# A change to a kernel

A Trainium2 kernel in raw Bass. Each change is traced through the code before it is run; then its result is given, and at the end why.

## The inputs

From the reference program:

~~~python
D_MODEL = 1024
BATCH = 1
SEQ = 512
DEPTH = 2
DEC_BATCH = 8
DEC_SEQ = 1
PAST_LEN = 2048
PAGE_SIZE = 128
N_MIXERS = 2
N_HEADS = 8
QK_NOPE_DIM = 128
QK_ROPE_DIM = 64
QK_HEAD_DIM = QK_NOPE_DIM + QK_ROPE_DIM
V_HEAD_DIM = 128
Q_LORA_RANK = D_MODEL // 2
KV_LORA_RANK = D_MODEL // 4
ROPE_THETA = 10000.0
CONV_WIDTH = 3
D_FF = 2816
EPS = 1e-6
Q_BLOCK = 128
ATTN_SCALE = QK_HEAD_DIM ** -0.5
kernel_name = "hybrid_mla_shortconv_macaron_step"
_drawn_inputs = setup_inputs
def setup_inputs(seed: int = 0) -> dict:
    key = jax.random.key(seed)
    ks = iter(jax.random.split(key, 40))
    f32 = jnp.float32
    def w(shape, fan_in):
        return jax.random.normal(next(ks), shape, f32) * (fan_in ** -0.5)
    def gain(shape):
        return 1.0 + 0.05 * jax.random.normal(next(ks), shape, f32)
    n_pages = PAST_LEN // PAGE_SIZE
    n_used = DEC_BATCH * n_pages
    n_pool = (n_used * 5) // 4
    x_prompt = jax.random.normal(next(ks), (BATCH, SEQ, D_MODEL), f32)
    x_sample = jax.random.normal(next(ks), (DEC_BATCH, DEC_SEQ, D_MODEL), f32)
    cache_latent = jax.random.normal(next(ks), (n_pool, PAGE_SIZE, KV_LORA_RANK), f32)
    cache_krope = jax.random.normal(next(ks), (n_pool, PAGE_SIZE, QK_ROPE_DIM), f32)
    state_conv = jax.random.normal(next(ks), (DEC_BATCH, CONV_WIDTH - 1, D_MODEL), f32)
    page_table = jax.random.permutation(next(ks), n_pool)[:n_used].reshape(DEC_BATCH, n_pages).astype(jnp.int32)
    return {
        "x_prompt": x_prompt, "x_sample": x_sample,
        "cache_latent": cache_latent, "cache_krope": cache_krope, "state_conv": state_conv,
        "page_table": page_table,
        "norm_ffn1": gain((DEPTH, D_MODEL)),
        "w_ffn1_gate": w((DEPTH, D_MODEL, D_FF), D_MODEL),
        "w_ffn1_up": w((DEPTH, D_MODEL, D_FF), D_MODEL),
        "w_ffn1_down": w((DEPTH, D_FF, D_MODEL), D_FF),
        "norm_mix": gain((DEPTH, D_MODEL)),
        "norm_ffn2": gain((DEPTH, D_MODEL)),
        "w_ffn2_gate": w((DEPTH, D_MODEL, D_FF), D_MODEL),
        "w_ffn2_up": w((DEPTH, D_MODEL, D_FF), D_MODEL),
        "w_ffn2_down": w((DEPTH, D_FF, D_MODEL), D_FF),
        "w_dq": w((D_MODEL, Q_LORA_RANK), D_MODEL),
        "q_a_norm": gain((Q_LORA_RANK,)),
        "w_uq": w((Q_LORA_RANK, N_HEADS, QK_HEAD_DIM), Q_LORA_RANK),
        "w_dkv": w((D_MODEL, KV_LORA_RANK + QK_ROPE_DIM), D_MODEL),
        "kv_a_norm": gain((KV_LORA_RANK,)),
        "q_norm": gain((QK_HEAD_DIM,)),
        "k_norm": gain((QK_HEAD_DIM,)),
        "w_uk": w((KV_LORA_RANK, N_HEADS, QK_NOPE_DIM), KV_LORA_RANK),
        "w_uv": w((KV_LORA_RANK, N_HEADS, V_HEAD_DIM), KV_LORA_RANK),
        "w_o_attn": w((N_HEADS, V_HEAD_DIM, D_MODEL), N_HEADS * V_HEAD_DIM),
        "w_conv_in": w((D_MODEL, 3 * D_MODEL), D_MODEL),
        "conv_w": w((CONV_WIDTH, D_MODEL), CONV_WIDTH),
        "w_conv_out": w((D_MODEL, D_MODEL), D_MODEL),
    }
def setup_inputs(seed=0):
    import zlib
    import numpy as np
    out = dict(_drawn_inputs(seed))
    spreads = {}
    factors = {'q_a_norm': 5.504, 'q_norm': 5.68, 'k_norm': 5.401}
    for name, (base, spread) in spreads.items():
        noise = np.random.default_rng([zlib.crc32(name.encode()), seed]).standard_normal(out[name].shape)
        drawn = base * np.exp(spread * noise) if base else spread * noise
        out[name] = __import__('jax').numpy.asarray(drawn.astype(out[name].dtype))
    for name, factor in factors.items():
        out[name] = (out[name] * factor).astype(out[name].dtype)
    return out
~~~

## The kernel

This version passes the check below. Parts that the changes do not touch are left out, as marked.

~~~python
from contextlib import ExitStack
import numpy as np
import concourse.bass as bass
from concourse import mybir
F32 = mybir.dt.float32
F32R = mybir.dt.float32r
I32 = mybir.dt.int32
ALU = mybir.AluOpType
ACT = mybir.ActivationFunctionType
AX = mybir.AxisListType
P = 128
D = 1024
KD = D // P
SEQ = 512
QT = SEQ // P
DEC = 8
T = SEQ + DEC
# ... lines 18 to 36 left out
THETA = 10000.0
NEG = -1e30
CONV = 3
RAW = 4
UC = 1024
DOWN = (8, 8, NF - 16)
NT = QT + 1
ROW = CL + 2 + ROPE
ONE = CL
# ... lines 46 to 51 stand in the diff
    return P if i < QT else DEC
def cols(t, start, n):
    return t[:, start:start + n] if isinstance(start, int) else t[:, bass.ds(start, n)]
class Unit:
    def __init__(self, base, it=0, step=0):
        assert step % RAW == 0
        self.slot, self.half = base % RAW, base % 2
        self.n = base + step * it
        self.turn = base // RAW + (step // RAW) * it
class Chain:
    def __init__(self, eng, sem):
        self.eng, self.sem, self.n = eng, sem, 0
    def link(self, ins):
        self.n += 1
        ins.then_inc(self.sem, 1)
        self.eng.wait_ge(self.sem, self.n)
def build(nc, a, out, stages=("ffn0", "mla", "ffn1", "ffn2", "conv", "ffn3")):
    ctx = ExitStack()
    with ctx:
        def sb(name, shape, dt=F32, scope=ctx):
            return scope.enter_context(nc.sbuf_tensor(name, shape, dt))
        def sem(name):
            return ctx.enter_context(nc.semaphore(name))
        ps = ctx.enter_context(nc.psum_tensor("ps", [P, 8, 512], F32))
        xT = sb("xT", [P, KD * T])
        raw = sb("raw", [P, RAW, UC])
        w_hi = sb("w_hi", [P, 2, UC], F32R)
        w_lo = sb("w_lo", [P, 2, UC], F32R)
        ident = sb("ident", [P, P])
        ones = sb("ones", [P, P])
        gain = sb("gain", [P, 72])
        acc = sb("acc", [P, T])
        sq = sb("sq", [P, T])
# ... lines 85 to 96 left out
        with ExitStack() as z:
            h_hi = sb("h_hi", [P, KD * T], F32R, z)
            h_lo = sb("h_lo", [P, KD * T], F32R, z)
# ... lines 100 to 105 left out
        with ExitStack() as m:
# ... lines 107 to 109 left out
            silu_t = sb("silu_t", [P, T], F32, m)
            up_t = sb("up_t", [P, T], F32, m)
            hid_t = sb("hid_t", [P, T], F32, m)
# ... lines 113 to 116 left out
        with ExitStack() as m:
            x_nat = sb("x_nat", [P, QT, D], F32, m)
            xs_nat = sb("xs_nat", [DEC, D], F32, m)
            gain_rows = sb("gain_rows", [72, P], F32, m)
# ... lines 121 to 130 left out
        with ExitStack() as m:
# ... lines 132 to 192 left out
            same_head = sb("same_head", [P, H], F32, m)
            qa_hi = sb("qa_hi", [P, KC, DEC, H], F32R, m)
            qa_lo = sb("qa_lo", [P, KC, DEC, H], F32R, m)
            s_new = sb("s_new", [DEC, DEC, H], F32, m)
            mxp = sb("mxp", [P, QT * H], F32, m)
            nb = sb("nb", [P, QT * H], F32, m)
            sums = sb("sums", [P, QT * H], F32, m)
            rs = sb("rs", [P, QT * H], F32, m)
# ... lines 201 to 208 stand in the diff
        gate_scaled, silu_made, up_scaled = sem("gate_scaled"), sem("silu_made"), sem("up_scaled")
        hid_made, hid_hi_made, hid_done = sem("hid_made"), sem("hid_hi_made"), sem("hid_done")
        y_turned, y_copied, y_out = sem("y_turned"), [sem("y_copied_dve"), sem("y_copied_act")], [sem("y_out0"), sem("y_out1")]
        dve_step, act_step, pool_step = sem("dve_step"), sem("act_step"), sem("pool_step")
        stores, rows_out = sem("stores"), sem("rows_out")
        rows_in, wu_in, wuv_in, cq_nat_made, kv_nat_made = (
            sem("rows_in"), sem("wu_in"), sem("wuv_in"), sem("cq_nat_made"), sem("kv_nat_made"))
        cqn_made, latn_made, tv_made, tv_hi_made, tv_lo_made = (
            sem("cqn_made"), sem("latn_made"), sem("tv_made"), sem("tv_hi_made"), sem("tv_lo_made"))
        kr_made, job_read, turned, q_post_made, k_post_made = (
            sem("kr_made"), sem("job_read"), sem("turned"), sem("q_post_made"), sem("k_post_made"))
        rope_made, qsq_made, row_rec, row_root, ksum_made = (
            sem("rope_made"), sem("qsq_made"), sem("row_rec"), sem("row_root"), sem("ksum_made"))
        latnew_made, wuk_turned, wukT_made, qa_heads, kr_turned = (
            sem("latnew_made"), sem("wuk_turned"), sem("wukT_made"), sem("qa_heads"), sem("kr_turned"))
        kr_newT_made, qa_hi_made, qa_made, s_new_raw, s_new_read = (
            sem("kr_newT_made"), sem("qa_hi_made"), sem("qa_made"), sem("s_new_raw"), sem("s_new_read"))
        scores_made, neg_made, exp_made, pn_made, p_turned = (
            sem("scores_made"), sem("neg_made"), sem("exp_made"), sem("pn_made"), sem("p_turned"))
        pt_made, o_made, o_hi_made, o_lo_made, attn_left = (
            sem("pt_made"), sem("o_made"), sem("o_hi_made"), sem("o_lo_made"), sem("attn_left"))
        t_made, lath_made, latl_made, krt_made, k_made = (
            sem("t_made"), sem("lath_made"), sem("latl_made"), sem("krt_made"), sem("k_made"))
        squares_made, scores_copied, kss_made, query_set, krq_made = (
            sem("squares_made"), sem("scores_copied"), sem("kss_made"), sem("query_set"), sem("krq_made"))
        krs_made, kms_made, kinv_made, kroot_made, sc_scaled = (
            sem("krs_made"), sem("kms_made"), sem("kinv_made"), sem("kroot_made"), sem("sc_scaled"))
        mx_made, mxa_made, sc_ready, pr_made, pv_made = (
            sem("mx_made"), sem("mxa_made"), sem("sc_ready"), sem("pr_made"), sem("pv_made"))
        rden_made, ol_made, ol_turned, oT_made, os_made = (
            sem("rden_made"), sem("ol_made"), sem("ol_turned"), sem("oT_made"), sem("os_made"))
        kr_hi_made, kr_lo_made, own_den_made, qr_doubled, qr2_hi_made, same_head_made = (
            sem("kr_hi_made"), sem("kr_lo_made"), sem("own_den_made"), sem("qr_doubled"), sem("qr2_hi_made"),
            sem("same_head_made"))
        os_hi_made, os_lo_made = (
            sem("os_hi_made"), sem("os_lo_made"))
        cache_in = [[sem(f"cache{i}_in{g}") for g in range(PAGES // 4)] for i in range(2)]
        cache_ones = [sem("cache_ones0"), sem("cache_ones1")]
        state_in, state_T, state_copied = sem("state_in"), sem("state_T"), sem("state_copied")
        conv_read, u_made, z_made, zh_made, z_ready = (sem("conv_read"), sem("u_made"), sem("z_made"), sem("zh_made"),
                                                       sem("z_ready"))
        tail_made, tail_T, tails_copied = sem("tail_made"), sem("tail_T"), [sem("tail_copied_act"), sem("tail_copied_dve")]
        gate_w = [a["w_ffn1_gate"][0], a["w_ffn2_gate"][0], a["w_ffn1_gate"][1], a["w_ffn2_gate"][1]]
        up_w = [a["w_ffn1_up"][0], a["w_ffn2_up"][0], a["w_ffn1_up"][1], a["w_ffn2_up"][1]]
        down_w = [a["w_ffn1_down"][0], a["w_ffn2_down"][0], a["w_ffn1_down"][1], a["w_ffn2_down"][1]]
        ALL = ("ffn0", "mla", "ffn1", "ffn2", "conv", "ffn3")
        GAIN = [ALL.index(s) for s in stages]
# ... lines 256 to 271 left out
        def load_unit(sp, un, src, n, shape):
# ... lines 273 to 275 left out
            sp.dma_start(dst, src).then_inc(weights_in[un.slot], 16)
        def split_hi(act, un, n=UC, dst=None):
            act.wait_ge(weights_in[un.slot], 16 * (un.turn + 1))
            if not (isinstance(un.n, int) and un.n < 2):
                act.wait_ge(unit_used, un.n - 1)
            src = raw[:, un.slot, 0:n]
            if dst is not None:
                src = src.rearrange("p (k c) -> p k c", k=KC)
            nc.scalar.copy(w_hi[:, un.half, 0:n] if dst is None else dst, src).then_inc(unit_hi_made, 1)
        def split_lo(dve, un, n=UC, dst=None):
            dve.wait_ge(unit_hi_made, un.n + 1)
            src = raw[:, un.slot, 0:n]
            if dst is None:
                nc.vector.tensor_tensor(w_lo[:, un.half, 0:n], src, w_hi[:, un.half, 0:n],
                                        ALU.subtract).then_inc(unit_lo_made, 1)
            else:
                src = src.rearrange("p (k c) -> p k c", k=KC)
                nc.vector.tensor_tensor(dst[1], src, dst[0], ALU.subtract).then_inc(unit_lo_made, 1)
# ... lines 294 to 305 left out
        def publish_act(act, n, k):
            act.wait_ge(gains_made, 1)
            act.wait_ge(x_ready, KD * n + k + 1)
            nc.scalar.activation(cols(h_hi, k * T, T), cols(xT, k * T, T), ACT.Copy,
                                 scale=cols(gain, KD * GAIN[n] + k, 1)).then_inc(hh_made, 1)
            act.wait_ge(gains_made, 1)
            if not (n == 0 and k == 0):
                act.wait_ge(acc_done, KD * n + k)
            nc.scalar.activation(sq[:], cols(xT, k * T, T), ACT.Square).then_inc(sq_made, 1)
        def publish_dve(dve, n, k):
            dve.wait_ge(hh_made, KD * n + k + 1)
            nc.vector.scalar_tensor_tensor(out=cols(h_lo, k * T, T), in0=cols(xT, k * T, T),
                                           scalar=cols(gain, KD * GAIN[n] + k, 1), in1=cols(h_hi, k * T, T),
                                           op0=ALU.mult, op1=ALU.subtract).then_inc(h_ready, 1)
            dve.wait_ge(sq_made, KD * n + k + 1)
            dve.wait_ge(acc_cleared, n + 1)
            if not (n == 0 and k == 0):
# ... lines 323 to 328 stand in the diff
                                      start=True, stop=True)
            mm.then_inc(stats_made, 1)
        def norm_dve(dve, n):
            r = ROW_USE[n]
            dve.wait_ge(stats_made, n + 1)
            if r:
                dve.wait_ge(inv_made, r)
            nc.vector.memset(acc[:], 0.0).then_inc(acc_cleared, 1)
            nc.vector.tensor_scalar(two(inv[:]), slot(3), 1.0 / D, EPS, ALU.mult, ALU.add).then_inc(ms_made, 1)
            dve.wait_ge(ms_made, r + 1)
            nc.vector.reciprocal(sq[:], inv[:]).then_inc(recip_made, 1)
        def norm_act(act, n):
            r = ROW_USE[n]
            act.wait_ge(recip_made, r + 1)
            nc.scalar.activation(inv[:], sq[:], ACT.Sqrt).then_inc(inv_made, 1)
        def ffn_sp(sp, i, u0):
            gw = gate_w[i].rearrange("(k p) f -> p k f", p=P)
            uw = up_w[i].rearrange("(k p) f -> p k f", p=P)
            dw = down_w[i].rearrange("(k p) d -> p k d", p=P)
            def gate_up(it):
                for j in range(4):
# ... lines 350 to 355 stand in the diff
                gate_up(it)
            with sp.Fori(0, 2) as it:
                for j in range(12):
                    k0 = sum(DOWN[:j % 3])
                    nk = DOWN[j % 3]
                    load_unit(sp, Unit(u0 + 2 * NF + j, it, 12),
                              dw[:, k0:k0 + nk, bass.ds((4 * it + j // 3) * P, P)], nk * P, nk)
        def ffn_pe(pe, i, u0):
            n, f0 = FFN_NORM[i], NF * FFN_AT[i]
            def gate_up(it):
                first = isinstance(it, int)
                for j in range(4):
                    un = Unit(u0 + j, it, 4)
                    pe.wait_ge(unit_lo_made, un.n + 1)
                    if first and j == 0:
                        pe.wait_ge(x_ready, KD * n + 5)
                    if first and j == 3:
                        pe.wait_ge(inv_made, ROW_USE[n] + 1)
                    if not first and j % 2 == 0:
                        pe.wait_ge(hid_done, f0 + 2 * it + j // 2 - 1)
                    for k in range(KD):
                        if first and j == 0:
# ... lines 378 to 384 stand in the diff
                gate_up(it)
            with pe.Fori(0, 2) as it:
                for j in range(12):
                    m, p = j // 3, j % 3
                    un = Unit(u0 + 2 * NF + j, it, 12)
                    pe.wait_ge(unit_lo_made, un.n + 1)
                    if m == 0 and p == 0:
                        pe.wait_ge(hid_done, f0 + NF - 1)
                    if m == 0 and p == 2:
                        pe.wait_ge(hid_done, f0 + NF)
                    if p == 0:
                        pe.wait_ge(x_ready, KD * (n + 1) + 4 * it + m - 3)
# ... lines 397 to 400 left out
        def ffn_act(act, i, u0):
            n, f0 = FFN_NORM[i], NF * FFN_AT[i]
            def gate_up(it):
                for j in range(2):
                    t = f0 + 2 * it + j
                    split_hi(act, Unit(u0 + 2 * j + 2, it, 4))
                    if isinstance(it, int) and it == 0 and j == 0:
                        norm_act(act, n)
                    act.wait_ge(gate_scaled, t + 1)
                    nc.scalar.activation(silu_t[:], gate_t[:], ACT.Silu).then_inc(silu_made, 1)
                    split_hi(act, Unit(u0 + 2 * j + 3, it, 4))
                    act.wait_ge(hid_made, t + 1)
                    nc.scalar.copy(cols(g_hi, (2 * it + j) * T, T), hid_t[:]).then_inc(hid_hi_made, 1)
# ... lines 414 to 429 left out
        def ffn_dve(dve, i, u0):
            n, f0 = FFN_NORM[i], NF * FFN_AT[i]
            def gate_up(it):
                for j in range(2):
# ... lines 434 to 438 left out
                    dve.wait_ge(unit_used, Unit(u0 + 2 * j, it, 4).n + 1)
                    nc.vector.tensor_tensor(two(gate_t[:]), slot(2 * j), two(inv[:]), ALU.mult).then_inc(gate_scaled, 1)
                    split_lo(dve, Unit(u0 + 2 * j + 3, it, 4))
                    dve.wait_ge(unit_used, Unit(u0 + 2 * j + 1, it, 4).n + 1)
                    nc.vector.tensor_tensor(two(up_t[:]), slot(2 * j + 1), two(inv[:]), ALU.mult).then_inc(up_scaled, 1)
# ... lines 444 to 447 left out
                    nc.vector.tensor_tensor(hid_t[:], up_t[:], silu_t[:], ALU.mult).then_inc(hid_made, 1)
                    dve.wait_ge(hid_hi_made, t + 1)
                    nc.vector.tensor_tensor(cols(g_lo, (2 * it + j) * T, T), hid_t[:],
                                            cols(g_hi, (2 * it + j) * T, T), ALU.subtract).then_inc(hid_done, 1)
# ... lines 452 to 454 left out
            def down(it):
                for j in range(12):
# ... lines 457 to 459 left out
                    if j % 3 == 2:
                        m = j // 3
                        k = 4 * it + m
                        dve.wait_ge(unit_used, Unit(u0 + 2 * NF + j, it, 12).n + 1)
                        xk = two(cols(xT, k * T, T))
                        nc.vector.scalar_tensor_tensor(out=xk, in0=slot(m), scalar=0.5, in1=xk,
                                                       op0=ALU.mult, op1=ALU.add).then_inc(x_ready, 1)
# ... lines 467 to 478 left out
        def add_pe(pe, u0, n, mh, ml, operand=None):
            with pe.Fori(0, 2) as it:
                for j in range(4):
                    un = Unit(u0 + j, it, 4)
                    pe.wait_ge(unit_lo_made, un.n + 1)
                    pe.wait_ge(x_ready, KD * n + 4 * it + j - 3)
# ... lines 485 to 489 left out
        def add_act(act, u0, n, publish=True):
# ... lines 491 to 498 left out
        def add_dve(dve, u0, n, publish=True):
            with dve.Fori(0, 2) as it:
                for j in range(4):
                    split_lo(dve, Unit(u0 + j + 2, it, 4))
                    dve.wait_ge(unit_used, Unit(u0 + j, it, 4).n + 1)
                    xk = two(cols(xT, (4 * it + j) * T, T))
                    nc.vector.tensor_tensor(xk, slot(j), xk, ALU.add).then_inc(x_ready, 1)
# ... lines 506 to 520 left out
        def conv_pe(pe, u0):
            n = CONV_NORM
            pe.wait_ge(state_in, 16)
            pe.wait_ge(x_ready, KD * n + 8)
# ... lines 525 to 528 left out
            for j in range(3 * KD):
# ... lines 530 to 537 left out
                for k in range(KD):
                    if j == 0:
                        pe.wait_ge(h_ready, KD * n + k + 1)
# ... lines 541 to 547 left out
            pe.wait_ge(x_ready, KD * (n + 1) + 5)
# ... lines 549 to 553 left out
        def conv_act(act, u0):
            n = CONV_NORM
            def finish_tile(m):
                act.wait_ge(u_made, m + 1)
                nc.scalar.copy(tail[:, m, 0:2], ue[:, m % 2, DEC + SEQ:]).then_inc(tail_made, 1)
                nc.scalar.copy(tail[:, m, 2:], ue[:, m % 2, 0:DEC]).then_inc(tail_made, 1)
                act.wait_ge(z_made, m + 1)
                nc.scalar.copy(z_hi[:, m * T:(m + 1) * T], cz[:]).then_inc(zh_made, 1)
# ... lines 562 to 570 left out
            nc.scalar.copy(tail_nat[:, 0:512], ps[0:2 + DEC, 0, :]).then_inc(tails_copied[0], 1)
# ... lines 572 to 575 left out
        def conv_dve(dve, u0, step):
# ... lines 577 to 581 left out
            def finish_tile(m):
                dve.wait_ge(zh_made, m + 1)
                nc.vector.tensor_tensor(z_lo[:, m * T:(m + 1) * T], cz[:], z_hi[:, m * T:(m + 1) * T],
                                        ALU.subtract).then_inc(z_ready, 1)
                dve.wait_ge(z_ready, m + 1)
            for j in range(3 * KD):
# ... lines 588 to 602 left out
                nc.vector.tensor_tensor(two(cg[:]), gb, two(inv[:]), ALU.mult).then_inc(conv_read, 1)
                if m >= 2:
                    dve.wait_ge(tail_made, 2 * (m - 1))
                step.link(nc.vector.tensor_tensor(us[:, 0:DEC], cb[:, 0:DEC], inv[:, 0:DEC], ALU.mult))
                nc.vector.tensor_tensor(us[:, DEC + 2:], cb[:, DEC:], inv[:, DEC:], ALU.mult).then_inc(u_made, 1)
                dve.wait_ge(u_made, m + 1)
                past = stT[:, m, :].rearrange("p (b j) -> p j b", j=2)
                step.link(nc.vector.tensor_scalar(cy[:, 0:DEC], past[:, 0, :], w[0], None, ALU.mult))
                step.link(nc.vector.tensor_scalar(cy[:, DEC:], us[:, DEC:DEC + SEQ], w[0], None, ALU.mult))
                step.link(nc.vector.scalar_tensor_tensor(out=cy[:, 0:DEC], in0=past[:, 1, :], scalar=w[1],
                                                         in1=cy[:, 0:DEC], op0=ALU.mult, op1=ALU.add))
                step.link(nc.vector.scalar_tensor_tensor(out=cy[:, DEC:], in0=us[:, DEC + 1:DEC + 1 + SEQ], scalar=w[1],
                                                         in1=cy[:, DEC:], op0=ALU.mult, op1=ALU.add))
                step.link(nc.vector.scalar_tensor_tensor(out=cy[:, 0:DEC], in0=us[:, 0:DEC], scalar=w[2],
                                                         in1=cy[:, 0:DEC], op0=ALU.mult, op1=ALU.add))
                step.link(nc.vector.scalar_tensor_tensor(out=cy[:, DEC:], in0=us[:, DEC + 2:], scalar=w[2],
                                                         in1=cy[:, DEC:], op0=ALU.mult, op1=ALU.add))
                dve.wait_ge(conv_read, m + 1)
                nc.vector.tensor_tensor(cz[:], cy[:], cg[:], ALU.mult).then_inc(z_made, 1)
# ... lines 622 to 628 left out
        CQ, KV, UQ, UK, UV, WO = 0, 4, 8, 14, 16, 18
        J_K = 3 * NT
        J_Q = J_K + 2 * NT
        J_V = J_Q + 2
        J_QT = J_V + 2 * QT
        J_KT = J_QT + 3 * QT
        J_END = J_KT + 3 * QT
        rx, rcq, rlat, krss = 2, 5, 8, 9
# ... lines 637 to 642 stand in the diff
            return 2 + job - J_QT + 1
        def mla_sp(sp, u0):
            n = MLA_NORM
            dq, dkv = (a[w].rearrange("(k p) c -> p k c", p=P) for w in ("w_dq", "w_dkv"))
            uq = a["w_uq"].rearrange("(k p) h d -> p k (h d)", p=P)
            for j in range(4):
                load_unit(sp, Unit(u0 + CQ + j), dq[:, 2 * j:2 * j + 2, :], UC, 2)
            sp.wait_ge(x_ready, KD * (n + 1))
            for dst, src in ((q_row, a["q_a_norm"]), (kv_row, a["kv_a_norm"]), (gk_row, a["k_norm"]), (gqk, a["q_norm"])):
# ... lines 652 to 654 left out
            for j in range(4):
                load_unit(sp, Unit(u0 + KV + j), dkv[:, 2 * j:2 * j + 2, :], 2 * (CL + ROPE), 2)
            sp.dma_start(wu_raw[:], wuk_src).then_inc(wu_in, 16)
            for j in range(6):
                g, k = j // 2, 2 * (j % 2)
                load_unit(sp, Unit(u0 + UQ + j), uq[:, k:k + 2, g * 512:(g + 1) * 512], UC, 2)
            for g in range(2):
                load_unit(sp, Unit(u0 + UK + g), wuk_src[:, :, g * 512:(g + 1) * 512], UC, KC)
            for g in range(2):
                load_unit(sp, Unit(u0 + UV + g), wuv_src[:, :, g * 512:(g + 1) * 512], UC, KC)
# ... lines 665 to 670 left out
            def sequence(b, s, used=None):
                cache = (cache0, cache1)[s]
                for p in range(PAGES):
                    row = a["page_table"][b:b + 1, p:p + 1] if isinstance(b, int) else a["page_table"][bass.ds(b, 1), p:p + 1]
# ... lines 675 to 697 left out
        def mla_pe(pe, u0):
            n = MLA_NORM
            pe.wait_ge(x_ready, KD * n + 7)
            for u in range(4):
                un = Unit(u0 + CQ + u)
                pe.wait_ge(unit_lo_made, un.n + 1)
                pe.wait_ge(h_ready, KD * n + 2 * u + 2)
# ... lines 705 to 711 left out
                if u == 0:
                    pe.wait_ge(acc_done, KD * (n + 1))
# ... lines 714 to 817 left out
        def absorb_pe(pe):
# ... lines 819 to 836 left out
            nc.tensor.transpose(ps[0:ROPE, 4, 0:DEC], kr[0:DEC, QT, :], ident[0:DEC, 0:DEC]).then_inc(kr_turned, 1)
# ... lines 838 to 846 left out
        def absorb_act(act):
            for h in range(H):
# ... lines 849 to 851 left out
                nc.scalar.copy(wukT[:, h % 2, :], ps[:, 1 + h % 2, 0:CL]).then_inc(wukT_made, 1)
            act.wait_ge(kr_turned, 1)
            nc.scalar.copy(kr_newT[:], ps[0:ROPE, 4, 0:DEC]).then_inc(kr_newT_made, 1)
            act.wait_ge(qa_heads, H)
            for c in range(KC):
                src = ps[:, 0, c * H * DEC:(c + 1) * H * DEC].rearrange("p (h b) -> p h b", h=H)
                nc.scalar.copy(qa_hi[:, c].rearrange("p b h -> p h b"), src).then_inc(qa_hi_made, 1)
        def absorb_dve(dve, step):
# ... lines 860 to 876 left out
            nc.vector.tensor_tensor(s_new[:], s_new[:], own[:], ALU.add).then_inc(s_new_read, 1)
# ... lines 878 to 911 left out
        def prompt_act(act):
            for s in range(QT * H + 3):
                if s < QT * H:
# ... lines 915 to 919 left out
                    nc.scalar.activation(pn[:, s % 2, 0:nk], ps[:, i, 0:nk], ACT.Exp, bias=nb[:, s:s + 1],
                                         scale=qs[:, i, h:h + 1], accum_out=sums[:, s:s + 1]).then_inc(exp_made, 1)
# ... lines 922 to 932 left out
        def head_hi(act, h):
            act.wait_ge(o_made, h + 1)
            nc.scalar.copy(hv_hi[:, h, DEC:], ps[:, 6 + h % 2, :]).then_inc(o_hi_made, 1)
        def head_lo(dve, h):
            dve.wait_ge(o_hi_made, h + 1)
            nc.vector.tensor_tensor(hv_lo[:, h, DEC:], ps[:, 6 + h % 2, :], hv_hi[:, h, DEC:], ALU.subtract).then_inc(o_lo_made, 1)
        def prompt_dve(dve, step):
            for s in range(QT * H + 1):
                if s < QT * H:
# ... lines 942 to 946 left out
                    nc.vector.scalar_tensor_tensor(out=nb[:, s:s + 1], in0=mxp[:, s:s + 1], scalar=-1.0,
                                                   in1=qs[:, i, h:h + 1], op0=ALU.mult, op1=ALU.mult).then_inc(neg_made, 1)
                if s >= 1:
# ... lines 950 to 953 left out
                    nc.vector.tensor_scalar(pn[:, e % 2, 0:nk], pn[:, e % 2, 0:nk], rs[:, e:e + 1], None,
                                            ALU.mult).then_inc(pn_made, 1)
# ... lines 956 to 959 left out
        def decode_pe(pe):
            def turn(s, t, g, it):
# ... lines 962 to 972 left out
                nc.tensor.transpose(ps[:, o, CL:CL + P], kr_pair[:, t, :].bitcast(F32), ident[:]).then_inc(t_made, 1)
# ... lines 974 to 991 left out
            def pair(it, last):
                first = isinstance(it, int) and it == 0
# ... lines 994 to 1016 left out
            def keys_at(s, t, g, w, b, prev):
                first = isinstance(g, int) and g < 2
# ... lines 1019 to 1055 left out
        def decode_act(act):
# ... lines 1057 to 1088 left out
            def pair(it, last):
                first = isinstance(it, int) and it == 0
# ... lines 1091 to 1111 left out
            nc.scalar.copy(hv_hi[:, :, 0:DEC], ps[:, 3, 0:H * DEC].rearrange("p (h b) -> p h b", h=H)).then_inc(os_hi_made, 1)
# ... lines 1113 to 1120 left out
        def decode_dve(dve, step):
# ... lines 1122 to 1133 left out
            def lo(t, g):
                dve.wait_ge(lath_made, g + 1)
                nc.vector.tensor_tensor(latT_lo[:, t % 2, :], ps[:, 6 + t % 2, 0:CL], latT_hi[:, t % 2, :],
                                        ALU.subtract).then_inc(latl_made, 1)
            def sums_of(s, t, g, w):
                o = 3 * (w % 2)
                dve.wait_ge(squares_made, g + 1)
                nc.vector.tensor_reduce(sc[:, s, t, :], ps[:, o + 2, 2 * P:2 * P + 2 * H].rearrange("p (a h) -> p h a", a=2), AX.X,
                                        ALU.add).then_inc(scores_copied, 1)
                nc.vector.tensor_reduce(kss[:, s, t, :], ksq[:, t % 2, :].rearrange("p (h d) -> p h d", h=H), AX.X,
                                        ALU.add).then_inc(kss_made, 1)
            def softmax_part(s, cnt, t, g, o=0):
                if t == 0:
                    dve.wait_ge(krq_made, cnt)
                    nc.vector.tensor_reduce(krs[:], krq[:], AX.X, ALU.add).then_inc(krs_made, 1)
                if t == 1:
                    dve.wait_ge(krs_made, cnt)
                    dve.wait_ge(kss_made, g)
                    nc.vector.tensor_tensor(kms[:], kss[:, s], krs[:].unsqueeze(2).to_broadcast([P, PAGES, H]),
                                            ALU.add).then_inc(kms_made, 1)
                    dve.wait_ge(kms_made, 2 * cnt - 1)
                    nc.vector.tensor_scalar(kms[:], kms[:], 1.0 / HD, EPS, ALU.mult, ALU.add).then_inc(kms_made, 1)
                    dve.wait_ge(kms_made, 2 * cnt)
                    nc.vector.reciprocal(kinv[:], kms[:]).then_inc(kinv_made, 1)
                if t == 3:
                    dve.wait_ge(kroot_made, cnt)
                    dve.wait_ge(scores_copied, g)
                    nc.vector.tensor_tensor(sc[:, s, 0:PAGES, :], sc[:, s, 0:PAGES, :], kroot[:], ALU.mult).then_inc(sc_scaled, 1)
# ... lines 1162 to 1166 left out
                if t == 5:
                    dve.wait_ge(mxa_made, cnt)
                    nc.vector.tensor_tensor(sc[:, s], sc[:, s], mxa[:].unsqueeze(1).to_broadcast([P, PAGES + 1, H]),
                                            ALU.subtract).then_inc(sc_ready, 1)
                if t == 8:
# ... lines 1172 to 1174 left out
                    nc.vector.tensor_scalar(own_den[:], same_head[:], ol[:, CL:CL + 1], None, ALU.mult).then_inc(own_den_made, 1)
                if t == 11:
# ... lines 1177 to 1182 left out
                    nc.vector.tensor_tensor(dst, src, rden[:].unsqueeze(1).to_broadcast([P, KC, H]), ALU.mult).then_inc(oT_made, 1)
            def pair(it, last):
                first = isinstance(it, int) and it == 0
# ... lines 1186 to 1200 left out
            def kr_lo(s, q, n):
                cache = (cache0, cache1)[s]
                dve.wait_ge(kr_hi_made, n + 1)
                nc.vector.tensor_tensor(kr_pair[:, 4 * q:4 * q + 4, ROPE:], cache[:, 4 * q:4 * q + 4, KR:KR + ROPE],
                                        kr_pair[:, 4 * q:4 * q + 4, 0:ROPE], ALU.subtract).then_inc(kr_lo_made, 1)
# ... lines 1206 to 1215 left out
            nc.vector.tensor_tensor(hv_lo[:, :, 0:DEC], ps[:, 3, 0:H * DEC].rearrange("p (h b) -> p h b", h=H),
                                    hv_hi[:, :, 0:DEC], ALU.subtract).then_inc(os_lo_made, 1)
        def mla_act(act, u0):
# ... lines 1219 to 1221 left out
            def root(index, dst, src, scale=1.0):
                act.wait_ge(row_rec, index + 1)
                nc.scalar.activation(dst, src, ACT.Sqrt, scale=scale).then_inc(row_root, 1)
            def read_job(job, dst, src):
                nc.scalar.copy(dst, src).then_inc(job_read, 1)
# ... lines 1227 to 1233 left out
            act.wait_ge(acc_done, KD * (n + 1))
            act.wait_ge(sq_made, KD * (n + 1))
            for i in range(NT):
# ... lines 1237 to 1239 left out
                nc.scalar.activation(cq_nat[:, i, :], ps[:, i, :], ACT.Copy, scale=st[:, rx, i:i + 1]).then_inc(cq_nat_made, 1)
# ... lines 1241 to 1246 left out
            for i in range(NT):
# ... lines 1248 to 1251 left out
                nc.scalar.activation(kv_nat[:, i, :], src, ACT.Copy, scale=st[:, rx, i:i + 1]).then_inc(kv_nat_made, 1)
            for t in range(2 * NT):
# ... lines 1254 to 1259 left out
                nc.scalar.copy(dst[:, :, col0(i):col0(i) + width(i)], src).then_inc(tv_hi_made, 1)
# ... lines 1261 to 1267 left out
            def keys(g, i):
# ... lines 1269 to 1276 left out
                else:
                    act.wait_ge(ksum_made, 4 * (NT * g + i + 1))
                    nc.scalar.copy(sq[:, NOPE:NOPE + 1], ps[:, job % 8, 0:1]).then_inc(job_read, 1)
            def q_square(o):
                act.wait_ge(rope_made, o + 1)
                nc.scalar.activation(sqs[:], q_nat[:, ORDER[o], :], ACT.Square).then_inc(qsq_made, 1)
# ... lines 1283 to 1332 left out
        def mla_dve(dve, u0, step):
# ... lines 1334 to 1345 left out
            nc.vector.memset(acc[:], 0.0).then_inc(acc_cleared, 1)
# ... lines 1347 to 1355 left out
            for i in range(NT):
                nc.vector.scalar_tensor_tensor(out=cq_nat[:, i, :], in0=cq_nat[:, i, :], scalar=st[:, rcq, i:i + 1],
                                               in1=q_row[:], op0=ALU.mult, op1=ALU.mult).then_inc(cqn_made, 1)
# ... lines 1359 to 1363 left out
            def turned_lo(t):
# ... lines 1365 to 1369 left out
                nc.vector.tensor_tensor(dl[:, :, c], src, dh[:, :, c], ALU.subtract).then_inc(tv_lo_made, 1)
# ... lines 1371 to 1373 left out
            for i in range(NT):
                nc.vector.scalar_tensor_tensor(out=lat[:, i, :], in0=kv_nat[:, i, 0:CL], scalar=st[:, rlat, i:i + 1],
                                               in1=kv_row[:], op0=ALU.mult, op1=ALU.mult).then_inc(latn_made, 1)
# ... lines 1377 to 1402 left out
            def q_norm(o):
# ... lines 1404 to 1416 left out
                if o == 0:
# ... lines 1418 to 1422 left out
                    ins = nc.vector.tensor_tensor(qrs, qrs, qs[0:DEC, QT, :].unsqueeze(2).to_broadcast([DEC, H, ROPE]), ALU.mult)
# ... lines 1424 to 1436 left out
            link(nc.vector.tensor_tensor(stat8[:], rk[:], st[:, krss, :].unsqueeze(2).to_broadcast([P, NT, H]), ALU.add))
            rec(3 + NT, stat8[:], stat8[:], stat8[:], 1.0 / HD)
            dve.wait_ge(row_root, 4 + NT)
            for i in range(QT):
                x = k_nat[:, i, :].rearrange("p (h d) -> p h d", h=H)
                link(nc.vector.tensor_tensor(x, x, rk[:, i, :].unsqueeze(2).to_broadcast([P, H, NOPE]), ALU.mult))
                if i >= 2:
                    dve.wait_ge(turned, turned_jobs(J_KT + 3 * (i - 2) + 2))
                nc.vector.tensor_tensor(k_rope[:, i % 2, :].rearrange("p (h d) -> p h d", h=H),
                                        kr[:, i, :].unsqueeze(1).to_broadcast([P, H, ROPE]),
                                        rk[:, i, :].unsqueeze(2).to_broadcast([P, H, ROPE]), ALU.mult).then_inc(k_post_made, 1)
            lo(18)
            lo(19)
            absorb_dve(dve, step)
            prompt_dve(dve, step)
            dve.wait_ge(o_lo_made, H)
            nc.vector.memset(rden[:], 0.0).then_inc(attn_left, 1)
            dve.wait_ge(attn_left, 1)
            decode_dve(dve, step)
            add_dve(dve, u0 + WO, n + 1, publish=False)
# ... lines 1457 to 1472 stand in the diff
                                              pattern=[[-1, P]], channel_multiplier=1))
            step.link(nc.gpsimd.memset(own[:], 0.0))
            step.link(nc.gpsimd.memset(latnew[:], 1.0))
# ... lines 1476 to 1514 stand in the diff
        def end_pe(pe):
            pe.wait_ge(x_ready, final_x())
            for t in range(NT):
                c0, w = col0(t), width(t)
                if t >= 4:
                    for c in y_copied:
                        pe.wait_ge(c, t - 3)
                for k in range(KD):
                    mm = nc.tensor.transpose(ps[0:w, 2 * (t % 4) + k // 4, (k % 4) * P:(k % 4 + 1) * P],
                                             xT[:, k * T + c0:k * T + c0 + w], ident[:])
                    if k % 4 == 3:
                        mm.then_inc(y_turned, 1)
        def end_copy(eng, copy, half):
            for t in range(NT):
# ... lines 1529 to 1532 left out
                copy(y_nat[0:w, t % 2, half * 512:(half + 1) * 512], ps[0:w, 2 * (t % 4) + half, :]).then_inc(y_copied[half], 1)
# ... lines 1534 to 1544 left out
        FFN_AT = {int(s[-1]): k for k, s in enumerate([s for s in stages if s[:3] == "ffn"])}
# ... lines 1546 to 1574 left out
        def _(act):
# ... lines 1576 to 1583 left out
            end_copy(act, nc.scalar.copy, 1)
# ... lines 1585 to 1596 left out
_INS = ["x_prompt", "x_sample", "cache_latent", "cache_krope", "state_conv", "page_table",
# ... lines 1598 to 1600 left out
_OUTS = [("y_prompt", (1, SEQ, D)), ("y_sample", (DEC, 1, D)),
         ("latent_prompt", (1, SEQ, CL)), ("krope_prompt", (1, SEQ, ROPE)), ("conv_prompt", (1, CONV - 1, D)),
         ("latent_sample", (DEC, 1, CL)), ("krope_sample", (DEC, 1, ROPE)), ("conv_sample", (DEC, CONV - 1, D))]
def rope_tables():
    freq = THETA ** (-np.arange(RH) / RH)
    pos = np.concatenate([np.arange(SEQ), np.full(P, PAST)]).astype(np.float32)
    ang = (pos[:, None] * freq[None, :].astype(np.float32)).astype(np.float32)
    lay = lambda t: np.ascontiguousarray(t.reshape(NT, P, RH).transpose(1, 0, 2)).astype(np.float32)
    return lay(np.cos(ang)), lay(np.sin(ang))
def prepare(nc, inputs, stages=None):
# ... lines 1611 to 1616 stand in the diff
        a[name] = nc.dram_tensor(f"in_{name}", value.shape, mybir.dt.from_np(value.dtype), kind="ExternalInput").ap()
    for name, shape in _OUTS:
        out[name] = nc.dram_tensor(f"out_{name}", shape, F32, kind="ExternalOutput").ap()
    if stages is None:
        build(nc, a, out)
    else:
        build(nc, a, out, stages)
    return arrays
def kernel(**inputs):
# ... lines 1626 to 1631 left out
~~~

## The check

Each version is built for the chip and then run in the instruction-level simulator with its race detector on. The run must end, and the outputs must be finite and agree with the reference within bounds. A version can fail by a data race, a semaphore race, a deadlock, NaN or inf, wrong values, a read of memory that it has not written, or a refusal by the build. The simulator fills memory that was never written with NaN and refuses most reads of bytes that still belong to an earlier tile. The race detector takes semaphore waits and drains, with what follows from them, as order. Queue order serves between TensorE's matmuls and transposes, except in the row-tile case below; on another engine it does not order a compute instruction's write after an earlier compute instruction's read, whatever the distance. It also counts as data races, when nothing orders them, two engines on one PSUM bank and 32-partition quadrant, reads included; two matmuls from different row tiles of one tiling mode into one bank and quadrant; and two Pool instructions in which different Q7 cores both read or both write the same 16 partitions, the cores being counted from each operand's start partition. A wait on an engine's compute instruction covers its earlier compute instructions. Most reads of SBUF or PSUM bytes last written under another tensor's name are refused, padding included.

## Change 1, to the kernel above

~~~diff
--- before.py
+++ after.py
@@ -46,6 +46,8 @@
 KR = CL + 2
 QUAD = 32
 GROUPS = P // QUAD
+XHALF = D // 2
+XG, XS = 0, 72
 def col0(i):
     return DEC + P * i if i < QT else 0
 def width(i):
@@ -201,8 +203,8 @@
             kr_newT = sb("kr_newT", [ROPE, DEC], F32, m)
         weights_in = [sem(f"weights_in{i}") for i in range(RAW)]
         unit_hi_made, unit_lo_made, unit_used = sem("unit_hi_made"), sem("unit_lo_made"), sem("unit_used")
-        x_in, small_in, ident_made, consts_made = sem("x_in"), sem("small_in"), sem("ident_made"), sem("consts_made")
-        xt_made, gains_made, gains_T = sem("xt_made"), sem("gains_made"), sem("gains_T")
+        x_in, small_in, ident_in, consts_made = [sem("x_in0"), sem("x_in1")], sem("small_in"), sem("ident_in"), sem("consts_made")
+        xt_made, gains_made, gains_T, xs_made = sem("xt_made"), sem("gains_made"), sem("gains_T"), sem("xs_made")
         x_ready, hh_made, sq_made = sem("x_ready"), sem("hh_made"), sem("sq_made")
         h_ready, acc_done, acc_cleared = sem("h_ready"), sem("acc_done"), sem("acc_cleared")
         stats_made, ms_made, recip_made, inv_made = sem("stats_made"), sem("ms_made"), sem("recip_made"), sem("inv_made")
@@ -323,6 +325,8 @@
                 dve.wait_ge(acc_done, KD * n + k)
             nc.vector.tensor_tensor(acc[:], acc[:], sq[:], ALU.add).then_inc(acc_done, 1)
         def norm_pe(pe, n):
+            if n == 0:
+                pe.wait_ge(consts_made, 1)
             pe.wait_ge(acc_done, KD * (n + 1))
             for b in range(2):
                 mm = nc.tensor.matmul(ps[:, 6 + b, 0:HALF], ones[:], acc[:, b * HALF:(b + 1) * HALF],
@@ -350,6 +354,8 @@
                     f = (2 * it + j // 2) * P
                     src = gw if j % 2 == 0 else uw
                     src = src[:, :, f:f + P] if isinstance(f, int) else src[:, :, bass.ds(f, P)]
+                    if isinstance(it, int) and u0 + j == 0:
+                        continue
                     load_unit(sp, Unit(u0 + j, it, 4), src, UC, KD)
             gate_up(0)
             with sp.Fori(1, NF // 2) as it:
@@ -378,7 +384,7 @@
                             pe.wait_ge(h_ready, KD * n + k + 1)
                         mm = product(j, *w_unit(un, k), h_hi, h_lo, k, k == 0, k == KD - 1)
                     mm.then_inc(unit_used, 1)
-                    if first and j == 0:
+                    if first and j == (1 if n == 0 else 0):
                         norm_pe(pe, n)
             gate_up(0)
             with pe.Fori(1, NF // 2) as it:
@@ -637,6 +643,7 @@
         wuk_src = a["w_uk"].rearrange("(c p) h d -> p c (h d)", p=P)
         wuv_src = a["w_uv"].rearrange("(c p) h d -> p c (h d)", p=P)
         qr_twice = cq_nat[0:DEC, 0:2, :].rearrange("b a (h t d) -> b (a h) t d", h=H // 2, t=2)
+        square_t = (sq, silu_t, up_t, hid_t)
         hv_hi = h_hi[:].rearrange("p (k t) -> p k t", k=KD)
         hv_lo = h_lo[:].rearrange("p (k t) -> p k t", k=KD)
         def turned_jobs(job):
@@ -1457,16 +1464,23 @@
         def start_sp(sp):
             rows = [a["norm_ffn1"][0], a["norm_mix"][0], a["norm_ffn2"][0],
                     a["norm_ffn1"][1], a["norm_mix"][1], a["norm_ffn2"][1]] + [a["conv_w"][j] for j in range(CONV)]
-            for t in range(QT):
-                sp.dma_start(x_nat[:, t, :], a["x_prompt"][0, t * P:(t + 1) * P, :]).then_inc(x_in, 16)
-            sp.dma_start(xs_nat[:], a["x_sample"].rearrange("b o d -> (b o) d")).then_inc(x_in, 16)
+            sp.dma_start(xs_nat[:], a["x_sample"].rearrange("b o d -> (b o) d")).then_inc(small_in, 16)
+            sp.dma_start(ident[:], a["ident"]).then_inc(ident_in, 16)
             for n, r in enumerate(rows):
-                sp.dma_start(gain_rows[KD * n:KD * (n + 1), :], r.rearrange("(k p) -> k p", p=P)).then_inc(x_in, 16)
+                if n == 0:
+                    sp.dma_start(gain_rows[0:KD, :], r.rearrange("(k p) -> k p", p=P)).then_inc(small_in, 16)
+            for c in range(2):
+                for t in range(QT):
+                    sp.dma_start(x_nat[:, t, c * XHALF:(c + 1) * XHALF],
+                                 a["x_prompt"][0, t * P:(t + 1) * P, c * XHALF:(c + 1) * XHALF]).then_inc(x_in[c], 16)
+                if c == 0:
+                    sp.dma_start(raw[:, 0, :].rearrange("p (k c) -> p k c", k=KD),
+                                 gate_w[0].rearrange("(k p) f -> p k f", p=P)[:, :, 0:P]).then_inc(weights_in[0], 16)
+            for n, r in enumerate(rows):
+                if n:
+                    sp.dma_start(gain_rows[KD * n:KD * (n + 1), :], r.rearrange("(k p) -> k p", p=P)).then_inc(small_in, 16)
         def start_pool(pool):
             step = Chain(pool, pool_step)
-            step.link(nc.gpsimd.memset(ident[:], 0.0))
-            nc.gpsimd.affine_select(out=ident[:], in_=ident[:], compare_op=ALU.not_equal, fill=1.0, base=0,
-                                    pattern=[[-1, P]], channel_multiplier=1).then_inc(ident_made, 1)
             step.link(nc.gpsimd.memset(ones[:], 1.0))
             step.link(nc.gpsimd.memset(causal[:], 0.0))
             step.link(nc.gpsimd.affine_select(out=causal[:], in_=causal[:], compare_op=ALU.is_ge, fill=NEG, base=0,
@@ -1476,39 +1490,59 @@
             nc.gpsimd.affine_select(out=own[:], in_=own[:], compare_op=ALU.is_equal, fill=NEG, base=0,
                                     pattern=[[-1, DEC], [0, H]], channel_multiplier=1).then_inc(consts_made, 1)
         def start_pe(pe):
-            pe.wait_ge(ident_made, 1)
-            pe.wait_ge(consts_made, 1)
-            pe.wait_ge(x_in, 16 * (QT + 1 + 6 + CONV))
-            nc.tensor.transpose(ps[:, 7, 0:72], gain_rows[:], ident[0:72, 0:72]).then_inc(gains_T, 1)
+            pe.wait_ge(ident_in, 16)
+            pe.wait_ge(small_in, 16 * (1 + 6 + CONV))
+            nc.tensor.transpose(ps[:, 7, XG:XG + 72], gain_rows[:], ident[0:72, 0:72])
             for k in range(KD):
-                s = k % 4
-                if k == 3:
-                    pe.wait_ge(gains_made, 1)
+                mm = nc.tensor.transpose(ps[:, 7, XS + k * DEC:XS + (k + 1) * DEC], xs_nat[:, k * P:(k + 1) * P],
+                                         ident[0:DEC, 0:DEC])
+            mm.then_inc(gains_T, 1)
+            for k in range(KD):
+                if k % 4 == 0:
+                    pe.wait_ge(x_in[k // 4], 16 * QT)
+                if k >= 5:
+                    pe.wait_ge(x_ready, k - 4)
+                for t in range(QT):
+                    mm = nc.tensor.transpose(ps[:, 2 + k % 5, t * P:(t + 1) * P], x_nat[:, t, k * P:(k + 1) * P], ident[:])
+                mm.then_inc(xt_made, 1)
+        def start_act(act):
+            act.wait_ge(acc_cleared, 1)
+            nc.scalar.activation(silu_t[:, 0:1], acc[:, 0:1], ACT.Square)
+            act.wait_ge(gains_T, 1)
+            nc.scalar.copy(gain[:], ps[:, 7, XG:XG + 72]).then_inc(gains_made, 1)
+            nc.scalar.copy(xT[:].rearrange("p (k t) -> p k t", k=KD)[:, :, 0:DEC],
+                           ps[:, 7, XS:XS + KD * DEC].rearrange("p (k t) -> p k t", k=KD)).then_inc(xs_made, 1)
+            act.wait_ge(gains_made, 1)
+            act.wait_ge(xs_made, 1)
+            for k in range(KD):
+                act.wait_ge(xt_made, k + 1)
+                nc.scalar.copy(xT[:, k * T + DEC:(k + 1) * T], ps[:, 2 + k % 5, :]).then_inc(x_ready, 1)
+                act.wait_ge(x_ready, k + 1)
+                nc.scalar.activation(h_hi[:, k * T:(k + 1) * T], xT[:, k * T:(k + 1) * T], ACT.Copy,
+                                     scale=gain[:, KD * GAIN[0] + k:KD * GAIN[0] + k + 1]).then_inc(hh_made, 1)
+                if k in (0, 4):
+                    split_hi(act, Unit(k // 4))
+            for k in range(KD):
                 if k >= 4:
-                    pe.wait_ge(x_ready, k - 3)
-                for t in range(QT):
-                    nc.tensor.transpose(ps[:, 2 * s, t * P:(t + 1) * P], x_nat[:, t, k * P:(k + 1) * P], ident[:])
-                nc.tensor.transpose(ps[:, 2 * s + 1, 0:DEC], xs_nat[:, k * P:(k + 1) * P],
-                                    ident[0:DEC, 0:DEC]).then_inc(xt_made, 1)
-        def start_act(act):
-            act.wait_ge(gains_made, 1)
-            for k in range(KD):
-                publish_act(act, 0, k)
-                if k < 2:
-                    split_hi(act, Unit(k))
+                    act.wait_ge(acc_done, k - 3)
+                nc.scalar.activation(square_t[k % 4][:], xT[:, k * T:(k + 1) * T], ACT.Square).then_inc(sq_made, 1)
         def start_dve(dve):
             nc.vector.memset(acc[:], 0.0).then_inc(acc_cleared, 1)
-            dve.wait_ge(gains_T, 1)
-            nc.vector.tensor_copy(gain[:], ps[:, 7, 0:72]).then_inc(gains_made, 1)
             dve.wait_ge(gains_made, 1)
             for k in range(KD):
-                dve.wait_ge(xt_made, k + 1)
-                s = k % 4
-                nc.vector.tensor_copy(xT[:, k * T + DEC:(k + 1) * T], ps[:, 2 * s, :])
-                nc.vector.tensor_copy(xT[:, k * T:k * T + DEC], ps[:, 2 * s + 1, 0:DEC]).then_inc(x_ready, 1)
-                publish_dve(dve, 0, k)
-                if k < 2:
-                    split_lo(dve, Unit(k))
+                dve.wait_ge(hh_made, k + 1)
+                nc.vector.scalar_tensor_tensor(out=h_lo[:, k * T:(k + 1) * T], in0=xT[:, k * T:(k + 1) * T],
+                                               scalar=gain[:, KD * GAIN[0] + k:KD * GAIN[0] + k + 1],
+                                               in1=h_hi[:, k * T:(k + 1) * T],
+                                               op0=ALU.mult, op1=ALU.subtract).then_inc(h_ready, 1)
+                if k in (0, 4):
+                    split_lo(dve, Unit(k // 4))
+            dve.wait_ge(acc_cleared, 1)
+            for k in range(KD):
+                dve.wait_ge(sq_made, k + 1)
+                if k:
+                    dve.wait_ge(acc_done, k)
+                nc.vector.tensor_tensor(acc[:], acc[:], square_t[k % 4][:], ALU.add).then_inc(acc_done, 1)
         STORES = 3 * ("conv" in stages)
         def final_x():
             return KD * (1 + len(stages))
@@ -1611,6 +1645,7 @@
     arrays, a, out = {}, {}, {}
     given = {n: inputs[n] for n in _INS}
     given["rope_cos"], given["rope_sin"] = rope_tables()
+    given["ident"] = np.eye(P, dtype=np.float32)
     for name, value in given.items():
         value = np.ascontiguousarray(value)
         arrays[f"in_{name}"] = value
~~~

### Trace

1. The hunks in order.
   - Constants `XHALF` = 512, `XG` = 0 and `XS` = 72.
   - Semaphores: `x_in` becomes two, `ident_in` replaces `ident_made`, `xs_made` is new, `small_in` gets new increments.
   - `norm_pe` waits on `consts_made` when n is 0.
   - `gate_up` on SP skips unit 0.
   - For n = 0, `norm_pe` runs after j == 1.
   - `square_t` names `sq, silu_t, up_t, hid_t`.
   - `start_sp` reorders the loads and brings in `ident` and unit 0. `start_pool` loses the `ident` build.
   - `start_pe` packs the gains and sample columns into bank 7 and rotates the prompt over banks 2 to 6.
   - `start_act` takes over the PSUM copies and splits off the squares. `start_dve` keeps the h_lo, unit-lo and acc work.
   - `prepare` adds the `ident` array.

2. DMA counts. `small_in` gets 1 sample load, 1 row load and then 8 more, so 10 × 16 = 160, and PE waits `16 * (1 + 6 + CONV)` = 160. Each `x_in[c]` gets 4 × 16 = 64 against `16 * QT` = 64. `ident_in` is 16 against 16. Each wait asks for the full total, so no partial completion can satisfy it. Prompt columns for k = 0..3 lie in 0:512 (c = 0) and for k = 4..7 in 512:1024, matching `x_in[k // 4]`.

3. Was `small_in` already counted elsewhere? It is declared in the old code, and no printed line before the change increments it. The MLA row loads at lines 652-654 are left out; a separate `rows_in` is declared beside `wu_in` and `wuv_in`. If those rows used `small_in`, 160 extra counts would let a later wait pass early. Nothing printed shows such a use, so this remains only a risk. A hidden use of `ident_made` would be a build error, and none is printed either.

4. Unit 0. The start DMA fills `raw[:, 0, :]` viewed as [128, 8, 128] from columns 0:P of `gate_w[0]` and adds 16 to `weights_in[0]`. The skipped trip has it = 0, j = 0, u0 = 0, so f = 0 and the source is the same. In the Fori, `it` is not an int, and j = 1..3 give a nonzero sum, so only that load is dropped. `split_hi` for Unit(0) waits `16 * (0 + 1)` and Unit(1) waits on `weights_in[1]`, loaded later by SP. SP has no wait in `start_sp`, so neither starves.

5. Bank 7. PE writes gains in columns 0:72 and samples in 72:136, with `gains_T` on the last. Shapes: [72,128] to [128,72] with `ident[0:72, 0:72]`, then [8,128] to [128,8]. Do the row tiles conflict? All eight sample transposes start at row 0, and the 72-row one also starts at row 0 under a larger tile, so there are not two different row tiles of one mode. The Trainium skill's TensorE page says matmuls complete in program order, so the last increment covers the first. Each is a transpose with nothing accumulated, so cleared bits lose nothing. ACT reads both ranges after `gains_T`; PE next touches bank 7 in `norm_pe`.

6. Banks 2 to 6. k = 0,1,2,3,4 use banks 2,3,4,5,6; k = 5,6,7 reuse 2,3,4. k = 5 waits `x_ready` 1, k = 6 waits 2 and k = 7 waits 3. ACT's copy k increments `x_ready`, so each reuse follows its reader.

7. Could ffn0 products hit banks still being read? Product j = 0 goes to slot 0, and no start transpose uses banks 0 and 1. Product j = 1 goes to slot 1, banks 2 and 3, whose last readers are ACT copies k = 5 and 6. `norm_pe` no longer stands before j = 1. However, product j = 0 at k = 7 waits `h_ready` 8. That follows DVE's trip 7, which waited `hh_made` 8, which ACT issued after `act.wait_ge(x_ready, 8)`. All eight copies are finished, and slots 2 and 3 are free by the same chain.

8. `norm_pe` at j == 1. It waits `consts_made` 1, which is on Pool's last start instruction and covers `ones`. It then waits `acc_done` 8 and writes banks 6 and 7. DVE's `norm_dve` waits `stats_made` 1. PE's j = 3 waits `inv_made`, so slot 3 is not overwritten before it is read. Does a cycle arise? j = 1 needs `unit_lo_made` 2, produced at DVE trip k = 4 in the start. ACT's Unit(2) split needs only `unit_used` 1. The `acc_done` chain needs only start instructions, so there is no cycle.

9. `gain` and sample columns. ACT writes `gain` (`gains_made`) and the sample part of all eight `xT` tiles (`xs_made`), then waits on both before using either. The view [P, 8, 8] matches on both sides. Copy k fills columns 8:520 and ACT waits `x_ready` k + 1 before reading all 520. DVE's `hh_made` wait transitively covers both parts, and its `gains_made` wait covers the scalar.

10. Squares ring. Trips k = 0..3 write sq, silu_t, up_t and hid_t; k = 4 waits `acc_done` 1, k = 7 waits 4. DVE's add k reads buffer k % 4 and increments `acc_done` to k + 1, so each buffer is free when rewritten. The DVE adds wait `acc_done` k before touching `acc`, and the first waits `acc_cleared` 1.

11. The table-warming activation reads `acc[:, 0:1]` after `acc_cleared` 1 and writes `silu_t[:, 0:1]`. The write of `silu_t` at k = 1 comes after ACT's wait on its own `gains_made`, which covers the earlier instruction. DVE's first add into `acc` follows `sq_made` 1, which covers that read.

12. Does `silu_t` share bytes with `x_nat`, `xs_nat` or `gain_rows`? They belong to sibling scopes. The start scope shows 16384 + 4096 + 512 = 20992 bytes from the common base. Lines 107-109 precede `silu_t` and are left out. The FFN needs `g_hi`, `g_lo` and `gate_t`, and two 22 × 520 × 4 = 45760-byte tiles would put `silu_t` far beyond 20992. That placement cannot be confirmed on the page, but no printed line contradicts it.

13. The handover to ffn0. ACT's Silu write waits `gate_scaled`, a DVE instruction after the adds. DVE's writes of `up_t` and `hid_t` follow `stats_made`, which rests on `acc_done` 8. The reciprocal into `sq` waits `ms_made`. Totals at the end of the start are x_ready, hh_made, h_ready, sq_made and acc_done all 8 and acc_cleared 1, which the later `KD * n` formulas expect. DVE's first increment of `x_ready` past 8 comes after ACT's eight.

14. `ident`: a [128,128] float32 array becomes `in_ident`, stored in `a` as the other given arrays are, and is loaded before any transpose by `pe.wait_ge(ident_in, 16)`. Its values equal the old Pool-made ones.

15. Weighing. No printed line yields a fault. The riskiest new access is the early use of `silu_t`, `up_t` and `hid_t` while `x_nat` is live; its reuse is closed by `act.wait_ge(acc_done, k - 3)`, while its placement depends on unseen allocations. Next is product j = 1 into banks 2 and 3, closed by the `h_ready` wait at k = 7. The forecast is that the version will pass, with hidden `small_in` uses and scope overlap as the remaining doubt.

Verdict before the run: it passes the check (chance of passing: 82 in 100).

### Result

The version passed the check.

## Why change 1 passed

A near version failed with a data race:

~~~text
RaceCondition: Single-core race (core 0)
READ(ones) without proper synchronization with prior op WRITE(ones) which is Pool instruction #5, but this READ is only synchronized with Pool instructions through #4.
Prior Instruction I-2603 :  PL Memset out=[dt.float32@ones_set:[[128, 128], [1, 128]]] mode=Const constant=1065353216  update:S[pool_step]++1
Current Instruction I-2789 :  PE Matmult wait:S[acc_done]>=8 out=[dt.float32@ps_set+3072:[[4096, 128], [1, 260]]] in=[dt.float32@acc_set:[[520, 128], [1, 260]], dt.float32@ones_set:[[128, 128], [1, 128]]] start_tensor_calc=True stop_tensor_calc=True tile_size=(128, 128) tile_position=(0, 0) 
~~~

From that version to this one:

~~~diff
--- before.py
+++ after.py
@@ -326,4 +326,6 @@
             nc.vector.tensor_tensor(acc[:], acc[:], sq[:], ALU.add).then_inc(acc_done, 1)
         def norm_pe(pe, n):
+            if n == 0:
+                pe.wait_ge(consts_made, 1)
             pe.wait_ge(acc_done, KD * (n + 1))
             for b in range(2):
~~~

`norm_pe` multiplies by `ones[:]`, which Pool fills with `nc.gpsimd.memset(ones[:], 1.0)`. Before the change, `start_pe` had `pe.wait_ge(consts_made, 1)` among its opening waits, and it covered that memset for every later TensorE instruction. The change removes that wait from `start_pe` together with the one on `ident_made`, and puts the same `consts_made` wait into `norm_pe` under `if n == 0:`.

The near version differs only by lacking those two lines. Its message names the pair: I-2603, the Pool memset of `ones`, and I-2789, the matmul on `acc` and `ones` that carries only `wait:S[acc_done]>=8`. The `acc_done` count comes from DVE adds fed by ACT squares. The printed start code on those engines waits for nothing that follows Pool's `ones` write, so eight adds say nothing about it. The message puts the write at Pool #5 and the known order at #4.

`consts_made` rises on Pool's last start instruction. By the check's stated rule, a wait on an engine's compute instruction covers its earlier compute instructions, so the memset is ordered. Later `norm_pe` calls come after this wait on the same engine and need none of their own. The Trainium skill's architecture overview says that engines run in parallel and synchronize only through semaphores.

On a chip. No chip run of this version is shown, and a pass in the simulator leaves that open.

The trace in hindsight. The forecast was right. Step 8 decided it: it tied `ones` to `consts_made` and to Pool's last start instruction. The same step has two false phrases. "The `acc_done` chain needs only start instructions" is wrong: ACT's squares follow `split_hi` of Unit(1), which waits on `weights_in[1]`, loaded by `ffn_sp`. "ACT's Unit(2) split needs only `unit_used` 1" omits the wait `weights_in[2]` >= 16. Neither makes a cycle in the run. Step 15 ranked `silu_t` placement above the `ones` read, the only place a run showed to break. Steps 3 and 12 rested on left-out lines; the pass settles, for the simulator, their doubts about other uses of `small_in` and about scope overlap. Step 7's bank for each product also rests on unprinted lines.

To carry over. When a change removes or moves a wait from the head of an engine's queue, list every later operand on that engine that it covered, among them here `ones` as well as `ident`, and find the wait that now orders each.
